# A change to a kernel

A Trainium2 kernel in raw Bass. Each change is traced through the code before it is run; then its result is given, and at the end why.

## The inputs

From the reference program:

~~~python
D_MODEL = 1024
BATCH = 1
SEQ = 256
DEPTH = 2
N_A_LAYERS = (DEPTH + 1) // 2
N_B_LAYERS = DEPTH // 2
DIFF_HEAD_DIM = 64
DIFF_V_DIM = 2 * DIFF_HEAD_DIM
DIFF_HEADS = D_MODEL // DIFF_V_DIM
MOBA_HEAD_DIM = 64
MOBA_HEADS = D_MODEL // MOBA_HEAD_DIM
MOBA_BLOCK = 256
MOBA_TOPK = 3
D_FF = 4 * D_MODEL
REL_BUCKETS = 32
REL_MAX_DIST = 128
REL_HEADS = 2 * DIFF_HEADS
Q_BLOCK = 128
DEEPNORM_ALPHA = (2 * DEPTH) ** 0.25
DEEPNORM_BETA = (8 * DEPTH) ** -0.25
LN_EPS = 1e-5
DEPTH_2 = 1
RET_HEADS = 4
RET_DK = 256
RET_DV = 256
RET_CHUNK = 128
MLA_HEADS = 8
MLA_NOPE = 128
MLA_ROPE = 64
MLA_V = 128
MLA_Q_LORA = 384
MLA_KV_LORA = 256
ATTN_BLOCK = 128
ROPE_THETA = 10000.0
N_GROUPS = 4
EXPERTS_PER_GROUP = 8
TOP_K = 2
D_EXPERT = 256
EPS = 1e-6
RET_QK_W = RET_HEADS * RET_DK
RET_V_W = RET_HEADS * RET_DV
MLA_V_W = MLA_HEADS * MLA_V
SPLITS = [RET_QK_W, RET_QK_W, RET_V_W, RET_V_W, MLA_Q_LORA, MLA_KV_LORA, MLA_ROPE, D_MODEL, D_MODEL]
IN_W = sum(SPLITS)
def setup_inputs(seed=0):
    out = dict(first_inputs(seed))
    for name, value in second_inputs(seed + 1).items():
        if name != "x":
            out[name + "_2"] = value
    return out
def setup_inputs(seed=0):
    import zlib
    import numpy as np
    out = dict(_drawn_inputs(seed))
    spreads = {}
    factors = {'lam_a': 8.0,
     'subln_a': 7.066,
     'b_ada_2': 2.784,
     'norm1_2': 6.261,
     'norm2_2': 4.839,
     'q_norm_2': 8.0,
     'kv_norm_2': 8.0,
     'b_grp_2': 6.046,
     'b_exp_2': 5.93,
     'final_norm_2': 2.834}
    for name, (base, spread) in spreads.items():
        noise = np.random.default_rng([zlib.crc32(name.encode()), seed]).standard_normal(out[name].shape)
        drawn = base * np.exp(spread * noise) if base else spread * noise
        out[name] = __import__('jax').numpy.asarray(drawn.astype(out[name].dtype))
    for name, factor in factors.items():
        out[name] = (out[name] * factor).astype(out[name].dtype)
    return out
~~~

## The kernel

This version passes the check below. Parts that the changes do not touch are left out, as marked.

~~~python
import math
from contextlib import ExitStack
import numpy as np
import concourse.bass as bass
from concourse import mybir
D = 1024
KT = D // 128
SEQ = 256
QT = SEQ // 128
D_FF = 4096
PAIRS = D_FF // 256
RING = 4
# ... lines 13 to 18 left out
EXPERTS = 32
SLOTS = 32
ROUNDS = SEQ // SLOTS
QUADS = EXPERTS // 4
CHUNKS = ROUNDS * QUADS
# ... lines 24 to 26 left out
EPS = 1e-6
# ... lines 28 to 80 left out
def program(nc, A):
# ... lines 82 to 84 left out
    with ctx:
        def sb(name, shape, dt=f32):
            return ctx.enter_context(nc.sbuf_tensor(name, shape, dt))
# ... lines 88 to 98 left out
        h_tm = sb("h_tm", [128, QT, D])
# ... lines 100 to 107 left out
        q_t = sb("q_t", [128, KT, SEQ])
# ... lines 109 to 111 left out
        mod = sb("mod", [128, 6144])
        stage = sb("stage", [128, 2, 1024])
        rows = sb("rows", [128, 2, 1024])
        rows_g, rows_b = rows[:, 0, :], rows[:, 1, :]
        pe_rope = rows[:, :, :].rearrange("p a b -> p (a b)")[:, 0:1536].rearrange("p (a t) -> p a t", a=6)
        late_mask = rows[:, 1, 512:896]
        with nc.sbuf_tensor("chunk_tabs", [128, 8 + 72], i32) as chunk_tabs:
            tabs = chunk_tabs
# ... lines 120 to 128 left out
        st6 = sb("st6", [128, 8, 2, 6])
        mv = sb("mv", [128, 8, 2])
        sv = sb("sv", [128, 8])
        sr = sb("sr", [128, 8])
        rstd = sb("rstd", [128, 8])
# ... lines 134 to 149 left out
        bias = big[:, 0:4096].rearrange("p (h k) -> p h k", h=16)
# ... lines 151 to 168 left out
        def carve(part, *dims):
            size = math.prod(dims)
# ... lines 171 to 180 left out
        hid_e = carve(0, 256)
        silu_e = carve(0, 256)
        turned = carve(0, 512)
        y_hi, y_lo = (x_lo[:, 4 * i:4 * i + 4, :].rearrange("p (a b) t -> p a (b t)", a=2) for i in range(2))
        place_t = hid_hi[:, 0, 0, :]
        w3_first = [stage[:, :, :].rearrange("p a b -> p (a b)"), mod[:, 0:2048], big[:, 0:2048], big[:, 2048:4096]]
        w2_slots = [big[:, 4096:6144], v_tm[:, :, :].rearrange("p a b -> p (a b)"), mod[:, 2048:4096],
                    o_tm[:, :, :].rearrange("p a b -> p (a b)")]
        upto = carve(1, QUADS, QUADS)
        steps_of = carve(1, QUADS, ROUNDS)
# ... lines 191 to 194 left out
        passed = mod[:, 4096:4672].rearrange("p (i s) -> p i s", s=QUADS)
        w3_other = [(q_t[:, :, :].rearrange("p a b -> p (a b)"),), (h_tm[:, :, :].rearrange("p a b -> p (a b)"),),
                   (rows[:, :, :].rearrange("p a b -> p (a b)"),), (mod[:, 4096:5120], w3_half[:, :])]
# ... lines 198 to 204 left out
        gates, picked, posn = (carve(1, QT, EXPERTS) for _ in range(3))
        w_rt = carve(1, KT, 36)
        now = sb("now", [128, 8])
        gate_now = sb("gate_now", [128, 8])
# ... lines 209 to 214 stand in the diff
            return [(slice(4 * half, 4 * half + 4), slice(q * 128, (q + 1) * 128)) for half in range(2)
                    for q in range(QT)]
        def halves_of_tiles():
            return [(slice(4 * half, 4 * half + 4), slice(q * 128, (q + 1) * 128)) for q in range(QT)
# ... lines 219 to 221 left out
        def head_banks(c):
            return pp[:, :, :] if c >= 6 else acc[:, 2 * (c % 2):2 * (c % 2) + 2, :]
        def head_bank(c, m):
            return head_banks(c)[:, m, :]
        acc = ctx.enter_context(nc.psum_tensor("acc", [128, 4, 512], f32))
        pp = ctx.enter_context(nc.psum_tensor("pp", [128, 2, 512], f32))
        tp = ctx.enter_context(nc.psum_tensor("tp", [128, 2, 512], f32))
        ret_bank = [acc[:, i, :] for i in (0, 2, 1, 3)]
        up_bank, turn_bank, y_bank = pp[:, 0, :], pp[:, 1, :], (tp[:, 0, :], tp[:, 1, :])
        def sem(name):
            return ctx.enter_context(nc.semaphore(name))
# ... lines 233 to 236 left out
        S = {n: sem(n) for n in """
            w_used half_used hi_ready lo_ready xf_ready x_split xh_ready part_ready tile_ready sq_done late_in mask_in consts_in x_in relb_in vec_in lam_in onehot_in rowsg_in rowsb_in small_in badd_in
            relb_set vecrow_set bias_mm bias_copied bias_dram bias_in vec_mm vec_done
            tp_ready tp_done tp_split v_done q_done k_done sc_ready nmax_ready exp_done attw_ready o_ready o_done
            oms_done osq_ready osq_rstd o_scaled ln_stat ln_rstd ln_out h_done relu_done hid_ready
            dve_chain pool_chain lam_ready lam_exp c_silu ada_step ada_done mod_mm mod_done modc_done
            lat_copied lat_stat lat_rstd lat_done rq_done rk_done uqr_in ukv_in ukv_used kpe_done uq_ready uq_done vmla_done
# ... lines 244 to 251 stand in the diff
            return w[kt * 128:(kt + 2) * 128, cols].rearrange("(k p) n -> p k n", p=128)
        def w_cols(w, cols):
            return w[:, cols].rearrange("(k p) n -> p k n", p=128)
        def raw_half(b, k):
# ... lines 256 to 278 left out
        def _(sp):
            def load(b, src, at=0):
                n = src.shape[1] * src.shape[2]
                if b >= RING:
                    old = b - RING
                    if is_split(old):
                        sp.wait_ge(S["lo_ready"], half_index(old, 1) + 1)
                    else:
                        sp.wait_ge(S["w_used"], whole_index(old) + 1)
                dst = ring[:, slot_of(b), 0:n].rearrange("p (k n) -> p k n", k=src.shape[1])
                sp.dma_start(dst, src).then_inc(w_full[slot_of(b)], 16)
            def cols(a, n):
                return slice(a, a + n)
            sp.dma_start(consts[:, :], A["consts"]).then_inc(S["consts_in"], 16)
            sp.dma_start(h_tm[:, :, :], A["x"][0, :, :].rearrange("(q p) n -> p q n", p=128)).then_inc(S["x_in"], 16)
            for layer in range(2):
# ... lines 295 to 314 left out
                for j in range(PAIRS):
# ... lines 316 to 318 left out
                    if layer == 1 and j == 4:
                        for x in range(2):
                            sp.dma_start(ukv[x], A["w_ukv_2"][0, 128 * x:128 * x + 128, :]).then_inc(S["ukv_in"], 16)
# ... lines 322 to 339 left out
            w2 = A["w2_2"][0, :, :, :, :].rearrange("g e (p k) n -> (g e) p k n", p=128)
            def load_part(dst, src, done):
                sp.dma_start(dst.rearrange("p (k n) -> p k n", k=src.shape[1]), src).then_inc(done, 16)
# ... lines 343 to 351 left out
            for b, w, c in ((B_RV, w_in, 2048), (B_RG, w_in, 3072), (B_GR, w_in, 4800), (B_GM, w_in, 5824),
                            (B_RO, A["w_ret_o_2"][0, :, :], 0), (B_MO, A["w_mla_o_2"][0, :, :], 0)):
                for i in range(4):
                    half, k = divmod(i, 2)
                    load(b + i, w[512 * k:512 * k + 512, cols(c + 512 * half, 512)].rearrange("(k p) n -> p k n", p=128))
                    if b + i == B_GR + 1:
                        sp.wait_ge(S["st_ready"], 4)
                        load_w3(0, 0)
                    elif b + i == B_RO + 2:
                        sp.wait_ge(S["yret_ready"], QT)
                        load_w3(0, 2)
                    elif b + i == B_MO + 1:
                        sp.wait_ge(S["xh_ready"], 20)
                        load_w3(0, 1)
            for i in range(4):
                load(B_WO + i, w_row_tiles(A["w_out_2"][0, :, :], 2 * i, cols(0, D)))
                if i == 1:
                    sp.wait_ge(S["ret_merged"], 2 * QT)
                    load_w3(0, 3)
            sp.wait_ge(S["mla_merged"], 2 * QT)
            load_w2(0, 0)
            for i in range(4):
                sp.wait_ge(S["lo_ready"], half_index(B_WO + i, 1) + 1)
                load_w1(0, slot_of(B_WO + i))
            sp.wait_ge(S["half_used"], half_index(B_WO + 3, 1) + 1)
# ... lines 377 to 379 left out
            sp.wait_ge(S["u_done"], QT)
            sp.wait_ge(S["lg_ready"], 1)
# ... lines 382 to 385 left out
            sp.wait_ge(S["tables_done"], 1)
            load_w3(1, 3)
            sp.wait_ge(S["res_in"], 1)
            load_w3(1, 1)
            sp.wait_ge(S["trips_ready"], 1)
            for s in range(1, QUADS):
                done = sp.value_load(tabs[0:1, s - 1:s], min_val=1, max_val=CHUNKS)
                if s + 1 < QUADS:
                    sp.wait_ge(S["w1_used"], done)
                    for e in range(4):
                        load_w1(s + 1, e)
                sp.wait_ge(S["w2_used"], done)
                if s + 1 < QUADS:
                    for e in range(4):
                        load_w2(s, e)
# ... lines 401 to 410 stand in the diff
                .then_inc(S["gain_in"], 16)
            for i in range(2 * QT):
                q, half = divmod(i, 2)
                cols = slice(512 * half, 512 * half + 512)
                sp.wait_ge(S["out_ready"], i + 1)
                sp.dma_start(A["out"][0, q * 128:(q + 1) * 128, cols], h_tm[:, q, cols]).then_inc(S["out_stored"], 16)
            sp.wait_ge(S["out_stored"], 32 * QT)
        @block.gpsimd
        def _(pool):
            n = [0]
            def link(ins):
                n[0] += 1
                ins.then_inc(S["pool_chain"], 1)
# ... lines 424 to 433 left out
            pool.dma_start(lam_rows, bass.AP(A["lam_a"].tensor, 0, [[0, 128], [1, 256]])).then_inc(S["lam_in"], 16)
# ... lines 435 to 439 left out
            link(pool.memset(mod[:, :], 0.0))
            pool.dma_start(mod[0:1, :], A["b_ada_2"]).then_inc(S["badd_in"], 16)
            pool.wait_ge(S["bias_dram"], 16)
            t = A["bias_dram"].tensor
            for a in range(GROUPS):
                src = bass.AP(t, 127 + (512 - RUN) * a, [[512 - 1, RUN], [COPIES * 512, 16], [1, 256]])
                pool.dma_start(bias[RUN * a:RUN * a + RUN, :, :], src).then_inc(S["bias_in"], 16)
# ... lines 447 to 481 left out
            pool.memset(turned, 0.0).then_inc(S["turned_done"], 1)
            pool.wait_ge(S["turned_done"], 1)
# ... lines 484 to 486 left out
            pool.tensor_copy(y_lo[:, 0, :], turned).then_inc(S["y0_low"], 1)
            pool.tensor_copy(y_lo[:, 1, :], turned).then_inc(S["y1_low"], 1)
        @block.tensor
        def _(pe):
# ... lines 491 to 669 left out
            def attention(layer):
# ... lines 671 to 711 left out
                def heads(g, count):
                    if layer == 0:
                        pe.wait_ge(S["o_scaled"], count)
# ... lines 715 to 1075 left out
            def gather(half):
                for j in range(4):
                    f = slice(512 * half + 128 * j, 512 * half + 128 * j + 128)
                    for q in range(QT):
                        last = pe.matmul(y_bank[half][:, 128 * j:128 * j + 128], u_tm[:, q, f], sel[:, q, :],
                                         start=(q == 0), stop=(q == 1))
                last.then_inc(S["xe_ready"], 1)
            busy(1, tp[:, 0, :])
            pe.wait_ge(S["u_done"], QT)
            pe.wait_ge(S["sel_ready"], 1)
            gather(0)
# ... lines 1087 to 1098 stand in the diff
                        last = pe.matmul(up_bank[32 * e:32 * e + 32, 256 * part:256 * part + 256],
                                         xe[:, kt, 32 * e:32 * e + 32], weight(e, slice(256 * kt, 256 * kt + 256)),
                                         start=(kt == 0), stop=(kt == KT - 1))
                return last
            def turn_chunk(i):
                pe.wait_ge(S["gsel_ready"], i + 1)
                pe.wait_ge(S["hid_done"], i + 1)
                for f in range(2):
                    pe.transpose(turn_bank[:, 128 * f:128 * f + 128], hid_e[:, 128 * f:128 * f + 128], ident)
                for q in range(QT):
                    last = pe.transpose(turn_bank[:, 256 + 128 * q:384 + 128 * q], gsel[:, q, :], ident)
                last.then_inc(S["turn_ready"], 1)
            def down_part(half, f):
                for e in range(4):
                    last = pe.matmul(y_bank[half][32 * e:32 * e + 32, :],
                                     turned[:, 128 * f + 32 * e:128 * f + 32 * e + 32],
                                     w2_slots[e][:, 1024 * f + 512 * half:1024 * f + 512 * half + 512],
# ... lines 1116 to 1122 left out
            chunks = 0
            for s in range(QUADS):
                begun, chunks = chunks, pe.value_load(tabs[0:1, s:s + 1], min_val=s + 1, max_val=CHUNKS)
                pe.wait_ge(w1_in[s % 2], 64 * (s // 2 + 1))
                with pe.Fori(begun, chunks) as i:
                    pe.wait_ge(S["xe_done"], i * 2 + 2)
                    up(0, lambda e, cols: w1_slots[:, 4 * (s % 2) + e, cols]).then_inc(S["w1_used"], 1)
                    pe.wait_ge(w3_in[s % 2], (80 if s % 2 else 64) * (s // 2 + 1))
                    up(1, lambda e, cols: third(s, e, cols)).then_inc(S["w3_used"], 1)
                    pe.wait_ge(S["sel_ready"], i + 2)
                    pe.wait_ge(S["y0_low"], i + 1)
                    gather(0)
                    combine(0)
                    pe.wait_ge(S["y1_low"], i + 1)
                    combine(1)
                    turn_chunk(i)
                    gather(1)
                    pe.wait_ge(S["w2_full"], 64 * s + 64)
                    pe.wait_ge(S["turned_done"], i + 2)
                    if s + 1 < QUADS:
                        pe.wait_ge(S["xe_done"], i * 2 + 3)
                        for f in range(2):
                            last = down_part(0, f)
                        last.then_inc(S["y0_ready"], 1)
                        pe.wait_ge(S["xe_done"], i * 2 + 4)
                        for f in range(2):
                            last = down_part(1, f)
                        last.then_inc(S["w2_used"], 1)
                    else:
                        pe.wait_ge(S["xe_done"], i * 2 + 4)
                        for half in range(2):
# ... lines 1154 to 1165 stand in the diff
            def copied(dsts, scales=None, shifts=None):
                g = groups[0]
                groups[0] += 1
                act.wait_ge(S["tp_ready"], g + 1)
                off = 0
                for i, dst in enumerate(dsts):
# ... lines 1172 to 1175 left out
                    if scales is None:
                        last = act.activation(dst, src, ACT.Copy)
                    elif shifts is None:
                        last = act.activation(dst, src, ACT.Identity, scale=scales[i])
                    else:
                        last = act.activation(dst, src, ACT.Identity, scale=scales[i], bias=shifts[i])
                    off += n
                last.then_inc(S["tp_done"], 1)
            def to_feature_major(dst, scale=None, shift=None, fast=True):
                for q in range(QT):
                    for half in range(2):
                        fs = range(4 * half, 4 * half + 4)
                        if scale is None:
                            copied([dst[:, 4 * half:4 * half + 4, q * 128:(q + 1) * 128]])
                        else:
                            copied([dst[:, f, q * 128:(q + 1) * 128] for f in fs], [scale(f) for f in fs],
                                   None if shift is None else [shift(f) for f in fs])
# ... lines 1193 to 1218 left out
            def high_part(b, k):
# ... lines 1220 to 1225 left out
                act.activation(shaped(high_half(b, k), raw), raw, ACT.Copy).then_inc(S["hi_ready"], 1)
# ... lines 1227 to 1240 left out
            act.activation(bias_rows, pp[0:16, 0, :], ACT.Copy).then_inc(S["bias_copied"], 1)
            high(B_ATT[0] + 1)
            def exps(n, b):
                act.wait_ge(S["nmax_ready"], n + 1)
                for m in range(2):
                    for q in range(QT):
                        cols = slice(0, 128) if q == 0 else slice(128, 384)
                        last = act.activation(prob[:, b, m, cols], prob[:, b, m, cols], ACT.Exp,
                                              bias=nmax[:, b, 2 * q + m:2 * q + m + 1],
                                              accum_out=esum[:, b, 2 * q + m:2 * q + m + 1])
                last.then_inc(S["exp_done"], 1)
            def attention(layer):
                b = B_ATT[layer]
                high(b + 2, n=2)
                if layer == 0:
                    act.wait_ge(S["vec_mm"], 1)
                    act.activation(vec[:, :], pp[:, 1, 0:128], ACT.Copy).then_inc(S["vec_done"], 1)
# ... lines 1258 to 1281 left out
                def squares(c):
                    if layer == 0:
                        act.wait_ge(S["o_done"], c + 1)
                        for q in range(QT):
                            last = act.activation(lam_rows[:, 128 * q:128 * q + 128],
                                                  o_tm[:, q, 128 * c:128 * c + 128], ACT.Square,
                                                  accum_out=head_ms[:, q, c:c + 1])
# ... lines 1289 to 1292 left out
                def heads_root(first, last, count):
                    if layer == 0:
                        act.wait_ge(S["osq_ready"], count)
                        act.activation(head_rstd[:, :, first:last], head_ms[:, :, first:last], ACT.Sqrt)\
                            .then_inc(S["osq_rstd"], 1)
                scale = lam_s[:, 1:2] if layer == 0 else None
# ... lines 1299 to 1338 left out
            def norm_root(i, q):
                act.wait_ge(S["ln_stat"], QT * i + q + 1)
                act.activation(rstd[:, q:q + 1], sr[:, q:q + 1], ACT.Sqrt).then_inc(S["ln_rstd"], 1)
# ... lines 1342 to 1369 left out
            def half_out(half, dst, function, done):
                for q in range(QT):
                    act.activation(dst[:, q, 512 * half:512 * half + 512], acc[:, 2 * q + half, :], function)\
                        .then_inc(done, 1)
# ... lines 1374 to 1376 left out
            def mod_rows(part):
                for half in range(2):
                    at = 2048 + 1024 * part + 512 * half
                    act.wait_ge(S["mod_mm"], 2 * part + half + 2)
                    act.activation(mod[:, at:at + 512], pp[:, half, :], ACT.Copy).then_inc(S["mod_done"], 1)
# ... lines 1382 to 1388 left out
            def mixer_root(q):
                act.wait_ge(S["r_stat"], q + 1)
                act.activation(rstd[:, 2 + q:3 + q], sr[:, 2 + q:3 + q], ACT.Sqrt).then_inc(S["r_rstd"], 1)
# ... lines 1392 to 1399 left out
            act.wait_ge(S["r_rstd"], 1)
            act.activation(o_tm[:, 0, :], h_tm[:, 0, :], ACT.Identity, scale=rstd[:, 2:3]).then_inc(S["r_row0"], 1)
# ... lines 1402 to 1418 left out
            act.activation(rstd[:, 0:4], sr[:, 0:4], ACT.Sqrt).then_inc(S["lat_rstd"], 1)
# ... lines 1420 to 1426 left out
            for pair in range(4):
                act.wait_ge(S["uq_ready"], pair + 1)
                act.activation(qn_t[:, 2 * pair:2 * pair + 2, :].rearrange("p a b -> p (a b)"), pp[:, pair % 2, :],
                               ACT.Copy).then_inc(S["uq_done"], 1)
            act.wait_ge(S["uq_done"], 6)
            for pair in range(4):
                act.wait_ge(S["uq_ready"], 6 + pair + 1)
                act.activation(kn_t[:, 2 * pair:2 * pair + 2, :].rearrange("p a b -> p (a b)"), pp[:, pair % 2, :],
                               ACT.Copy).then_inc(S["uq_done"], 1)
# ... lines 1436 to 1462 left out
            for h in range(4):
                act.wait_ge(S["y_ready"], h + 1)
                act.activation(o_tm[:, :, 256 * h:256 * h + 256], ret_bank[h].rearrange("p (a b) -> p a b", a=2),
                               ACT.Copy).then_inc(S["y_done"], 1)
            act.wait_ge(S["hn_stat"], 1)
            act.activation(rstd[:, :], sr[:, :], ACT.Sqrt).then_inc(S["hn_rstd"], 1)
# ... lines 1469 to 1509 left out
            def router_root(q):
                act.wait_ge(S["r_stat"], 2 + q + 1)
                act.activation(rstd[:, q:q + 1], sr[:, q:q + 1], ACT.Sqrt).then_inc(S["r_rstd"], 1)
            def router_turned(q):
                for half in range(2):
                    copied([q_t[:, 4 * half:4 * half + 4, q * 128:(q + 1) * 128]])
            act.activation(warm[:, :], rstd[:, 0:1], ACT.Sqrt)
# ... lines 1517 to 1520 left out
            act.activation(modc[:, 0, :], acc[:, 0, 0:8], ACT.Copy).then_inc(S["cols_done"], 1)
# ... lines 1522 to 1525 left out
            act.activation(brow[0:1, 0:36], acc[0:1, 1, 0:36], ACT.Copy).then_inc(S["crow_done"], 1)
            act.wait_ge(S["crow_mm"], 2)
            act.activation(lg_shift, pp[:, 0, 64:100], ACT.Copy).then_inc(S["crow_done"], 1)
            act.wait_ge(S["lg_max"], 1)
            for q in range(QT):
                last = act.activation(group_exp[:, q, :], lg_groups[:, q, :], ACT.Exp, bias=group_top[:, q:q + 1],
                                      accum_out=group_sum[:, q:q + 1])
# ... lines 1533 to 1535 left out
            def take_gathered(half):
                act.activation(xe[:, 4 * half:4 * half + 4, 0:128], y_bank[half].rearrange("p (a b) -> p a b", a=4),
                               ACT.Copy).then_inc(S["xe_done"], 1)
            for half in range(2):
                act.wait_ge(S["xe_ready"], half + 1)
# ... lines 1541 to 1555 stand in the diff
                act.activation(y_hi[:, 0, :].rearrange("p (a b) -> p a b", a=4), y_f[0], ACT.Copy)\
                    .then_inc(S["y0_done"], 1)
# ... lines 1558 to 1567 stand in the diff
            def link(ins):
                n[0] += 1
                ins.then_inc(S["dve_chain"], 1)
                dve.wait_ge(S["dve_chain"], n[0])
            def column(name, i=0):
# ... lines 1573 to 1579 left out
            def split_plain(scale=None, parts=None, count=4, out=x_pair, order=halves_of_tiles()):
                at = plain[0] % 4
                for place in (order[at:at + count] if parts is None else map(quarter, parts)):
# ... lines 1583 to 1587 left out
                    if scale is None:
                        last = dve.tensor_tensor(lo, src, hi, ALU.subtract)
                    else:
                        last = dve.scalar_tensor_tensor(lo, src, scale, hi, ALU.mult, ALU.subtract)
# ... lines 1592 to 1650 left out
            def attention(layer):
# ... lines 1652 to 1661 left out
                def second(c):
                    b = c % 2
                    dve.wait_ge(S["exp_done"], 8 * layer + c + 1)
                    if layer == 1:
                        dve.reciprocal(rsum[:, b, :], esum[:, b, :]).then_inc(S["attw_ready"], 1)
# ... lines 1667 to 1696 left out
                if layer == 0:
# ... lines 1698 to 1700 left out
                    dve.tensor_reduce(lam_s[:, 0:2], lam_t[:, :, :], AX.X, ALU.add).then_inc(S["lam_ready"], 1)
# ... lines 1702 to 1709 left out
                def heads_stat(first, last):
                    if layer == 0:
# ... lines 1712 to 1714 left out
                        dve.reciprocal(ms, ms).then_inc(S["osq_ready"], 1)
                def heads_scale(first, last, count):
                    if layer == 0:
                        dve.wait_ge(S["osq_rstd"], count)
                        for q in range(QT):
                            o3 = o_tm[:, q, 128 * first:128 * last].rearrange("p (h d) -> p h d", d=128)
                            r = head_rstd[:, q, first:last].unsqueeze(2).to_broadcast([128, last - first, 128])
                            ins = dve.tensor_tensor(o3, o3, r, ALU.mult)
                        ins.then_inc(S["o_scaled"], 1)
                scale = lam_s[:, 1:2] if layer == 0 else None
# ... lines 1725 to 1762 left out
            def gain_rows(count):
                dve.wait_ge(S["rowsg_in"], 16 * count)
                dve.wait_ge(S["rowsb_in"], 16 * count)
# ... lines 1766 to 1771 left out
                dve.wait_ge(S["h_done"], count)
            def row_stats(q, src, eps, done, rms=False):
# ... lines 1774 to 1783 left out
                dve.reciprocal(sr[:, q:q + 1], sv[:, q:q + 1]).then_inc(done, 1)
# ... lines 1785 to 1796 left out
            def tile_stat(q):
                link(dve.bn_aggr(mv[:, q, :], st6[:, q, :, :].rearrange("p a b -> p (a b)")))
                link(dve.tensor_scalar(sv[:, q:q + 1], mv[:, q, 1:2], LN_EPS, None, ALU.add))
                dve.reciprocal(sr[:, q:q + 1], sv[:, q:q + 1]).then_inc(S["ln_stat"], 1)
# ... lines 1801 to 1859 left out
            def last_norm(q):
# ... lines 1861 to 1863 left out
                dve.scalar_tensor_tensor(h_tm[:, q, :], o_tm[:, q, :], rstd[:, q:q + 1], rows_b,
                                         ALU.mult, ALU.add).then_inc(S["rows_ready"], 1)
# ... lines 1866 to 1871 left out
            def mixer_stat(q):
# ... lines 1873 to 1875 left out
                dve.reciprocal(sr[:, 2 + q:3 + q], sv[:, at]).then_inc(S["r_stat"], 1)
# ... lines 1877 to 1890 left out
            dve.wait_ge(S["r_rstd"], 2)
            dve.tensor_scalar(o_tm[:, 1, :], h_tm[:, 1, :], rstd[:, 3:4], None, ALU.mult).then_inc(S["r_out"], 1)
            split_input(3)
            low(B_C + 1, n=5)
            def rotate(out1, out2, bank, cos, sin, done, count, tmp):
# ... lines 1896 to 1901 left out
                dve.tensor_tensor(out2, a[:, 1, :], b[:, 0, :], ALU.add).then_inc(done, 1)
                dve.wait_ge(done, count)
# ... lines 1904 to 1917 left out
            dve.reciprocal(sr[:, 0:4], sv[:, 0:4]).then_inc(S["lat_stat"], 1)
# ... lines 1919 to 1940 left out
            def second(c):
                dve.wait_ge(S["exp_done"], 16 + c + 1)
                dve.reciprocal(rsum[:, c % 2, :], esum[:, c % 2, :]).then_inc(S["attw_ready"], 1)
# ... lines 1944 to 1998 left out
            dve.reciprocal(sr[:, :], sv[:, :]).then_inc(S["hn_stat"], 1)
# ... lines 2000 to 2055 left out
            def residual(q):
                bank = acc[:, 2 * q:2 * q + 2, :].rearrange("p a b -> p (a b)")
                link(dve.tensor_tensor(o_tm[:, q, :], bank, mod[:, 2048:3072], ALU.mult))
                dve.tensor_tensor(h_tm[:, q, :], h_tm[:, q, :], o_tm[:, q, :], ALU.add).then_inc(S["res_ready"], 1)
# ... lines 2060 to 2064 left out
            def scale(q):
                dve.wait_ge(S["res_ready"], q + 1)
                dve.tensor_tensor(o_tm[:, q, :], h_tm[:, q, :], mod[:, 4096:5120], ALU.mult).then_inc(S["m_ready"], 1)
            def shift(q):
                by_row, by_tile = "p (j k) -> p j k", "p (k j) -> p j k"
                dve.wait_ge(S["m_ready"], q + 1)
                dve.wait_ge(S["r_rstd"], 2 + q + 1)
                dve.scalar_tensor_tensor(u_tm[:, q, :].rearrange(by_tile, k=KT), o_tm[:, q, :].rearrange(by_row, k=KT),
                                         rstd[:, q:q + 1], mod[:, 3072:4096].rearrange(by_row, k=KT),
                                         ALU.mult, ALU.add).then_inc(S["u_done"], 1)
            def router_stat(q):
# ... lines 2076 to 2078 left out
                dve.reciprocal(sr[:, q:q + 1], sv[:, at]).then_inc(S["r_stat"], 1)
# ... lines 2080 to 2137 left out
            def select():
                dve.tensor_tensor(by_slot(sel), iota[:, 1:SLOTS + 1].unsqueeze(1).to_broadcast([128, 8, SLOTS]),
                                  now[:, :].unsqueeze(2).to_broadcast([128, 8, SLOTS]), ALU.is_equal)\
                    .then_inc(S["sel_ready"], 1)
# ... lines 2142 to 2148 left out
            link(dve.scalar_tensor_tensor(steps_of, most.unsqueeze(2).to_broadcast([128, QUADS, ROUNDS]), 1.0,
                                          limits.unsqueeze(1).to_broadcast([128, QUADS, ROUNDS]), ALU.max, ALU.is_gt))
            link(dve.tensor_reduce(counts, steps_of, AX.X, ALU.add))
            link(dve.tensor_tensor(steps_of, upto, counts.unsqueeze(1).to_broadcast([128, QUADS, QUADS]), ALU.mult))
            ends, quad_f = tabs_f[:, 0:8], tabs_f[:, 8:80]
            link(dve.tensor_reduce(ends, steps_of, AX.X, ALU.add))
            every_end = ends.unsqueeze(1).to_broadcast([128, 72, QUADS])
            link(dve.tensor_tensor(passed, iota.unsqueeze(2).to_broadcast([128, 72, QUADS]), every_end, ALU.is_ge))
            link(dve.tensor_reduce(quad_f, passed, AX.X, ALU.add))
            link(dve.tensor_scalar(quad_f, quad_f, float(QUADS - 1), None, ALU.min))
            dve.tensor_copy(tabs[:, :], tabs_f).then_inc(S["trips_ready"], 1)
            link(dve.tensor_tensor(passed, passed, every_end, ALU.mult))
            link(dve.tensor_reduce(base_f, passed, AX.X, ALU.max))
            dve.tensor_tensor(shift_f, iota, base_f, ALU.subtract).then_inc(S["tables_done"], 1)
            dve.wait_ge(S["tables_done"], 1)
# ... lines 2164 to 2166 left out
            dve.reciprocal(group_sum, group_sum)
            link(dve.tensor_scalar(first_gate, ratio, 1.0, None, ALU.add))
            dve.tensor_tensor(group_one, group_one, of_tiles(group_sum), ALU.mult)
            link(dve.reciprocal(first_gate, first_gate))
            link(dve.tensor_tensor(first_gate, first_gate, chosen, ALU.mult))
            link(dve.tensor_tensor(second_gate, first_gate, ratio, ALU.mult))
            dve.tensor_tensor(first_at, first_at, of_groups(first_gate), ALU.mult)
            link(dve.tensor_tensor(second_at, second_at, of_groups(second_gate), ALU.mult))
            link(dve.tensor_tensor(gates.rearrange(of_expert, e=8), first_at, second_at, ALU.add))
            link(dve.tensor_copy(of_tile(gate_now), gates[:, :, 0:4]))
# ... lines 2177 to 2188 stand in the diff
                    .then_inc(S["dve_chain"], 1)
# ... lines 2190 to 2239 stand in the diff
    pos = np.arange(SEQ, dtype=f)
    def rope(dim, copies):
        inv = (f(10000.0) ** (-np.arange(0, dim, 2, dtype=f) / f(dim))).astype(f)
        angle = pos[None, :] * inv[:, None]
# ... lines 2244 to 2285 left out
~~~

## The check

Each version is built for the chip and then run in the instruction-level simulator with its race detector on. The run must end, and the outputs must be finite and agree with the reference within bounds. A version can fail by a data race, a semaphore race, a deadlock, NaN or inf, wrong values, a read of memory that it has not written, or a refusal by the build. The simulator fills memory that was never written with NaN and refuses most reads of bytes that still belong to an earlier tile.

## Change 1, to the kernel above

~~~diff
--- before.py
+++ after.py
@@ -209,6 +209,8 @@
         slot_gate = sb("slot_gate", [128, 1])
         warm = sb("warm", [128, 1])
         squares = scr[:, 0, 0:1024]
+        places = turned[:, 256:512]
+        squares_f = q_t[:, 0:2, :].rearrange("p a b -> p (a b)")
         y_f = [k_t[:, 4 * half:4 * half + 4, 128:256] for half in range(2)]
         x_pair = x_hi, x_lo
         def tiles_of_halves():
@@ -244,8 +246,8 @@
             rv_done sret_ready st_ready y_ready y_done hn_stat hn_rstd rg_done gr_done yret_ready ret_merged gm_done
             mla_taken mla_merged out_stored out_ready
             r_stat r_rstd rows_ready r_row0 r_out res_ready m_ready sq2_done u_done cols_mm cols_done crow_mm crow_done lg_ready lg_max lg_exp lg_m2 lg_e2 mask_ready pos_ready trips_ready
-            sel_ready gsel_ready xe_ready xe_done w1_used res_in tables_done w3_used w2_used w2_full w2_rest gain_in silu_done hid_done turn_ready turned_done y0_ready y0_scaled y1_scaled y0_done y1_done y0_low y1_low
-            sums_ready final_chain
+            sel_ready gsel_ready xe_ready xe_done w1_used res_in tables_done w3_used w2_used w2_full w2_rest w2_last gain_in silu_done hid_done turn_ready turned_done y0_ready y0_scaled y1_scaled y0_done y1_done y0_low y1_low
+            sums_ready squared root_ready places_set gained
             """.split()}
         block = ctx.enter_context(nc.Block())
         def w_row_tiles(w, kt, cols):
@@ -401,10 +403,10 @@
                     sp.wait_ge(S["w3_used"], done)
                     for e in range(4):
                         load_w3(s + 1, e)
-            for f in range(2):
+            for f, at, size, done in ((0, 0, 1024, "w2_full"), (1, 0, 512, "w2_rest"), (1, 512, 512, "w2_last")):
                 for e in range(4):
-                    load_part(w2_slots[e][:, 1024 * f:1024 * f + 1024], w2[4 * QUADS - 4 + e, :, f:f + 1, :],
-                              S["w2_rest" if f else "w2_full"])
+                    load_part(w2_slots[e][:, 1024 * f + at:1024 * f + at + size],
+                              w2[4 * QUADS - 4 + e, :, f:f + 1, at:at + size], S[done])
             done = sp.value_load(tabs[0:1, QUADS - 1:QUADS], min_val=QUADS, max_val=CHUNKS)
             sp.wait_ge(S["w3_used"], done)
             sp.dma_start(rows_b, bass.AP(A["final_norm_2"].tensor, 0, [[0, 128], [1, 1024]]))\
@@ -1087,12 +1089,11 @@
             gather(1)
             residual_in(1).then_inc(S["res_in"], 1)
             pe.wait_ge(S["trips_ready"], 1)
-            def combine(half, stop=False, tiles=range(QT)):
-                for q in tiles:
+            def combine(half):
+                for q in range(QT):
                     for y in (y_hi, y_lo):
-                        last = pe.matmul(acc[:, 2 * q + half, :], place_t[:, 128 * q:128 * q + 128], y[:, half, :],
-                                         start=False, stop=stop and y is y_lo)
-                return last
+                        pe.matmul(acc[:, 2 * q + half, :], place_t[:, 128 * q:128 * q + 128], y[:, half, :],
+                                  start=False, stop=False)
             def up(part, weight):
                 for kt in range(KT):
                     for e in range(4):
@@ -1154,12 +1155,14 @@
                             down_part(half, 0)
                         pe.wait_ge(S["w2_rest"], 64)
                         down_part(0, 1).then_inc(S["y0_ready"], 1)
+                        pe.wait_ge(S["w2_last"], 64)
                         down_part(1, 1).then_inc(S["w2_used"], 1)
-            pe.wait_ge(S["y0_low"], chunks + 1)
-            combine(0, stop=True).then_inc(S["sums_ready"], 1)
-            pe.wait_ge(S["y1_low"], chunks + 1)
-            for q in range(QT):
-                combine(1, stop=True, tiles=[q]).then_inc(S["sums_ready"], 1)
+            pe.wait_ge(S["places_set"], 1)
+            for half in range(2):
+                pe.wait_ge(S["y0_scaled" if half == 0 else "y1_scaled"], chunks)
+                for q in range(QT):
+                    pe.matmul(acc[:, 2 * q + half, :], places[:, 128 * q:128 * q + 128], y_f[half],
+                              start=False, stop=True).then_inc(S["sums_ready"], 1)
         @block.scalar
         def _(act):
             groups = [0]
@@ -1541,15 +1544,19 @@
                 take_gathered(half)
             act.wait_ge(S["trips_ready"], 1)
             chunks = act.value_load(tabs[0:1, 7:8], min_val=QUADS, max_val=CHUNKS)
-            with act.Fori(0, chunks) as i:
-                act.wait_ge(S["w3_used"], i + 1)
+            def silu_of(done):
+                act.wait_ge(S["w3_used"], done)
                 act.activation(silu_e, up_bank[:, 0:256], ACT.Silu).then_inc(S["silu_done"], 1)
-                act.wait_ge(S["xe_ready"], i * 2 + 3)
-                take_gathered(0)
-                act.wait_ge(S["turn_ready"], i + 1)
+            def turned_of(done):
+                act.wait_ge(S["turn_ready"], done)
                 act.activation(turned[:, 0:256], turn_bank[:, 0:256], ACT.Copy)
                 act.activation(turned[:, 256:512], turn_bank[:, 256:512], ACT.Copy,
                                accum_out=slot_gate[:, 0:1]).then_inc(S["turned_done"], 1)
+            with act.Fori(0, chunks - 1) as i:
+                silu_of(i + 1)
+                act.wait_ge(S["xe_ready"], i * 2 + 3)
+                take_gathered(0)
+                turned_of(i + 1)
                 act.wait_ge(S["xe_ready"], i * 2 + 4)
                 take_gathered(1)
                 act.wait_ge(S["y0_scaled"], i + 1)
@@ -1558,10 +1565,28 @@
                 act.wait_ge(S["y1_scaled"], i + 1)
                 act.activation(y_hi[:, 1, :].rearrange("p (a b) -> p a b", a=4), y_f[1], ACT.Copy)\
                     .then_inc(S["y1_done"], 1)
-            act.activation(warm[:, :], slot_gate[:, :], ACT.Sqrt)
-            for q in range(QT):
-                act.wait_ge(S["r_stat"], 4 + q + 1)
-                act.activation(rstd[:, q:q + 1], sr[:, q:q + 1], ACT.Sqrt).then_inc(S["r_rstd"], 1)
+            silu_of(chunks)
+            act.wait_ge(S["xe_ready"], chunks * 2 + 1)
+            take_gathered(0)
+            turned_of(chunks)
+            act.wait_ge(S["xe_ready"], chunks * 2 + 2)
+            take_gathered(1)
+            act.activation(warm[:, :], rstd[:, 0:1], ACT.Sqrt)
+            def final_squares(half, q):
+                act.wait_ge(S["sums_ready"], 2 * half + q + 1)
+                act.activation(squares_f, acc[:, 2 * q + half, :], ACT.Square, accum_out=sv[:, 2 * half + q:2 * half + q + 1])\
+                    .then_inc(S["squared"], 1)
+            def final_root(q):
+                act.wait_ge(S["squared"], 3 + q)
+                act.wait_ge(S["r_stat"], 5)
+                act.activation(rstd[:, q:q + 1], sv[:, 2 + q:3 + q], ACT.Sqrt, scale=1.0 / D, bias=sv[:, 4 + q:5 + q])\
+                    .then_inc(S["root_ready"], 1)
+            final_squares(0, 0)
+            final_squares(0, 1)
+            final_squares(1, 0)
+            final_root(0)
+            final_squares(1, 1)
+            final_root(1)
         @block.vector
         def _(dve):
             n = [0]
@@ -2177,12 +2202,25 @@
             dve.wait_ge(S["trips_ready"], 1)
             chunks = dve.value_load(tabs[0:1, 7:8], min_val=QUADS, max_val=CHUNKS)
             base = n[0]
-            with dve.Fori(0, chunks) as i:
-                quad = dve.value_load(tabs[0:1, bass.ds(i + 9, 1)], min_val=0, max_val=QUADS - 1)
-                dve.wait_ge(S["sel_ready"], i + 1)
+            by_half, by_part = "p (j k) -> p j k", "p (k j) -> p j k"
+            def gates_of(done):
+                dve.wait_ge(S["sel_ready"], done)
                 dve.tensor_tensor(by_slot(gsel), by_slot(sel), gate_now[:, :].unsqueeze(2).to_broadcast([128, 8, SLOTS]),
                                   ALU.mult).then_inc(S["gsel_ready"], 1)
-                dve.wait_ge(S["gsel_ready"], i + 1)
+                dve.wait_ge(S["gsel_ready"], done)
+            def hidden_of(done):
+                dve.wait_ge(S["silu_done"], done)
+                dve.tensor_tensor(hid_e.rearrange(by_part, k=2), silu_e.rearrange(by_half, k=2),
+                                  up_bank[:, 256:512].rearrange(by_half, k=2), ALU.mult).then_inc(S["hid_done"], 1)
+            def scaled_of(half, done):
+                dve.wait_ge(S["y0_ready" if half == 0 else "w2_used"], done)
+                last_row = mod[:, 5120 + 512 * half:5632 + 512 * half].rearrange("p (a b) -> p a b", a=4)
+                dve.scalar_tensor_tensor(y_f[half], y_bank[half].rearrange("p (a b) -> p a b", a=4),
+                                         slot_gate[:, 0:1], last_row, ALU.mult, ALU.mult)\
+                    .then_inc(S[f"y{half}_scaled"], 1)
+            with dve.Fori(0, chunks - 1) as i:
+                quad = dve.value_load(tabs[0:1, bass.ds(i + 9, 1)], min_val=0, max_val=QUADS - 1)
+                gates_of(i + 1)
                 dve.tensor_copy(of_tile(gate_now), gates[:, :, bass.ds(quad * 4, 4)])
                 dve.tensor_tensor(of_tile(now), posn[:, :, bass.ds(quad * 4, 4)],
                                   shift_f[:, bass.ds(i + 1, 1)].unsqueeze(2).to_broadcast([128, QT, 4]), ALU.subtract)\
@@ -2190,50 +2228,45 @@
                 dve.wait_ge(S["dve_chain"], i + (base + 1))
                 dve.wait_ge(S["xe_ready"], i * 2 + 2)
                 select()
-                dve.wait_ge(S["silu_done"], i + 1)
-                by_row, by_part = "p (j k) -> p j k", "p (k j) -> p j k"
-                dve.tensor_tensor(hid_e.rearrange(by_part, k=2), silu_e.rearrange(by_row, k=2),
-                                  up_bank[:, 256:512].rearrange(by_row, k=2), ALU.mult).then_inc(S["hid_done"], 1)
+                hidden_of(i + 1)
                 dve.wait_ge(S["turned_done"], i + 2)
                 dve.tensor_scalar(place_t, turned[:, 256:512], 0.0, None, ALU.is_gt)
                 for half in range(2):
-                    dve.wait_ge(S["y0_ready" if half == 0 else "w2_used"], i + 1)
-                    last_row = mod[:, 5120 + 512 * half:5632 + 512 * half].rearrange("p (a b) -> p a b", a=4)
-                    dve.scalar_tensor_tensor(y_f[half], y_bank[half].rearrange("p (a b) -> p a b", a=4),
-                                             slot_gate[:, 0:1], last_row, ALU.mult, ALU.mult)\
-                        .then_inc(S[f"y{half}_scaled"], 1)
+                    scaled_of(half, i + 1)
                     dve.wait_ge(S[f"y{half}_done"], i + 1)
                     dve.tensor_tensor(y_lo[:, half, :].rearrange("p (a b) -> p a b", a=4), y_f[half],
                                       y_hi[:, half, :].rearrange("p (a b) -> p a b", a=4), ALU.subtract)\
                         .then_inc(S[f"y{half}_low"], 1)
+            gates_of(chunks)
+            dve.wait_ge(S["xe_ready"], chunks * 2)
+            select()
+            hidden_of(chunks)
+            dve.wait_ge(S["turned_done"], chunks + 1)
+            dve.tensor_scalar(places, places, 0.0, None, ALU.is_gt).then_inc(S["places_set"], 1)
+            scaled_of(0, chunks)
+            scaled_of(1, chunks)
             dve.wait_ge(S["gain_in"], 16)
-            fin = [0]
-            def flink(ins):
-                fin[0] += 1
-                ins.then_inc(S["final_chain"], 1)
-                dve.wait_ge(S["final_chain"], fin[0])
-            def final_half(q, half):
-                dve.wait_ge(S["sums_ready"], 1 if half == 0 else 2 + q)
-                return dve.bn_stats(st6[:, q, half, :], acc[:, 2 * q + half, :])
-            def final_stats(q):
-                flink(final_half(q, 1))
-                flink(dve.bn_aggr(mv[:, q, :], st6[:, q, :, :].rearrange("p a b -> p (a b)")))
-                flink(dve.scalar_tensor_tensor(sv[:, q:q + 1], mv[:, q, 0:1], mv[:, q, 0:1], mv[:, q, 1:2],
-                                               ALU.mult, ALU.add))
-                flink(dve.tensor_scalar(sv[:, q:q + 1], sv[:, q:q + 1], EPS, None, ALU.add))
-                dve.reciprocal(sr[:, q:q + 1], sv[:, q:q + 1]).then_inc(S["r_stat"], 1)
+            def final_gain(half, q):
+                dve.wait_ge(S["sums_ready"], 2 * half + q + 1)
+                cols = slice(512 * half, 512 * half + 512)
+                return dve.tensor_tensor(h_tm[:, q, cols], acc[:, 2 * q + half, :], rows_b[:, cols], ALU.mult)
             def final_rows(q):
-                dve.wait_ge(S["r_rstd"], 4 + q + 1)
+                dve.wait_ge(S["root_ready"], q + 1)
+                dve.reciprocal(sr[:, q:q + 1], rstd[:, q:q + 1]).then_inc(S["r_stat"], 1)
+                dve.wait_ge(S["r_stat"], 6 + q)
                 for half in range(2):
                     cols = slice(512 * half, 512 * half + 512)
-                    dve.scalar_tensor_tensor(h_tm[:, q, cols], acc[:, 2 * q + half, :], rstd[:, q:q + 1],
-                                             rows_b[:, cols], ALU.mult, ALU.mult).then_inc(S["out_ready"], 1)
-            final_half(0, 0)
-            final_half(1, 0)
-            final_stats(0)
-            final_stats(1)
-            final_rows(0)
-            final_rows(1)
+                    dve.tensor_scalar(h_tm[:, q, cols], h_tm[:, q, cols], sr[:, q:q + 1], None, ALU.mult)\
+                        .then_inc(S["out_ready"], 1)
+            for q in range(QT):
+                final_gain(0, q)
+            dve.wait_ge(S["squared"], QT)
+            dve.tensor_scalar(sv[:, 4:6], sv[:, 0:2], 1.0 / D, EPS, ALU.mult, ALU.add).then_inc(S["r_stat"], 1)
+            for q in range(QT):
+                final_gain(1, q).then_inc(S["gained"], 1)
+            dve.wait_ge(S["gained"], QT)
+            for q in range(QT):
+                final_rows(q)
 def constant_tables():
     f = np.float32
     t = {"ident": np.eye(128, dtype=f)}
~~~

### Trace

1. Hunks in order.
 - New views: `places = turned[:, 256:512]`; `squares_f`, which is 512 columns of `q_t`.
 - Semaphores: `w2_last squared root_ready places_set gained` added, `final_chain` dropped.
 - SP: the last quad's f=1 rows of w2 load as two column halves, on `w2_rest` and `w2_last`.
 - PE: `combine` loses its stop and tiles options; `w2_last` wait added; the final combine becomes four matmuls from `places` and `y_f` into acc banks 0, 2, 1, 3.
 - ACT: loop cut to `chunks - 1`, last chunk peeled; then Square sums into `sv` and Sqrt into `rstd`.
 - DVE: loop cut and peeled the same way; the final norm uses `final_gain`, `sv[:, 4:6]`, `sr`, `h_tm`.

2. SP loads. `w2[.., :, f:f+1, at:at+size]` is [128, 1, size], and the destination is `1024 * f + at`, of width size. For f=1, columns 1024..1535 go on `w2_rest` and 1536..2047 on `w2_last`, four DMAs each, so 64 and 64. `down_part(0, 1)` reads 1024..1535 after `w2_rest` 64, and `down_part(1, 1)` reads 1536..2047 after `w2_last` 64. The f=0 tuple is whole and still adds 64 to `w2_full`, so the wait of 64*7+64 = 512 is unchanged. Each piece is complete before its reader.

3. Does the peeled DVE chunk keep its counts? Take chunks = 8, where the loop runs i = 0..6. The initial select makes `sel_ready` 1. Trip 0 waits 1 and raises it to 2; trip 3 waits 4; trip 6 waits 7 and leaves 8. `gates_of(8)` waits 8, making `gsel_ready` 8. The tail then waits `xe_ready` 16, which is two initial gathers plus seven PE chunks of two. `select()` makes `sel_ready` 9, and PE at i=7 waits i+2 = 9. The chain closes without a cycle.

4. Is `gate_now` right for the last chunk? Trip 6 loads `i + 9` = 15, the entry for chunk 7, and writes `gate_now` and `now` after `gates_of(7)`. The copy precedes the `now` write, whose `dve_chain` increment is waited for, so the tail reads settled values. The tail's `select()` rewrites the same `sel` from unchanged `now`. PE gathers valid but unused rows with it. `gsel` was already finished, since `gates_of` waits on `gsel_ready`.

5. ACT for chunks = 8. Loop trips 0..6 wait `w3_used` 1..7, `xe_ready` 3..15 and 4..16, and `turn_ready` 1..7. The tail waits `w3_used` 8, `xe_ready` 17, `turn_ready` 8, `xe_ready` 18. PE at i=7 produces 17 and 18, and waits `xe_done` 16 and 18, which the tail's two `take_gathered` calls supply. `turned_done` reaches 1+8 = 9, matching PE's i+2 and the DVE's `chunks + 1`. `slot_gate` is rewritten only after `y1_scaled` 7, waited for in trip 6.

6. PE's `y0_low`: Pool gives 1 and the DVE gives 7, total 8. PE at i=7 waits 8 and combines chunk 6 with `place_t` of chunk 6. Chunk 7 is combined only by the final four matmuls. Nothing is counted twice or dropped.

7. Does the in-place `places` write disturb `turned`? `down_part` reads columns `128 * f + 32 * e` up to 255, and `places` begins at 256. PE waits `places_set` before using `places` as stationary. Layout: slots on partitions, tokens on columns, the layout `place_t` has. `y_f[half]` carries slots on partitions and 512 features, gated and scaled by `last_row`.

8. `y_f` hazards. The tail's `scaled_of(0)` overwrites `y_f[0]`; its ACT reader finished before `y0_done` 7, waited for in trip 6, and likewise `y1_done`. Its PE reader waits `y0_scaled` and `y1_scaled` at `chunks`. `xe` gathers write columns 0:128 of each tile if `xe` lies in `k_t`; `y_f` is 128:256.

9. Operand legality of the new matmul. `turned` already multiplies `w2_slots` in `down_part`, so it is a matmul operand beside the DMA-loaded f32 weights. `y_f` is the unsplit source of `y_hi` and `y_lo`; the line declaring `k_t` is left out, though `sb` defaults to f32. The moving AP is [128, 4, 128] against an output [128, 512]: 512 columns in one bank, strides within the partition. Whether the builder wants equal rank is not shown; the element counts agree.

10. Final sums. `sums_ready` 1..4 are banks 0, 2, 1, 3. `final_squares(half, q)` waits 2*half+q+1: (0,0)→1, (0,1)→2, (1,0)→3, (1,1)→4. They fill `sv` columns 0, 1, 2, 3. `final_gain` uses the same indices.

11. Norm arithmetic. After `squared` 2 the DVE sets `sv[:, 4:6]` to sum/D + EPS. ACT's root q waits `squared` 3+q and `r_stat` 5, then computes sqrt(sv[2+q]/D + sv[4+q]). That is the root of the mean square plus EPS over 1024 columns. `r_stat` stood at 4, as the removed wait `4 + q + 1` implies, so 5 means the new write. The reciprocals raise it to 6 and 7, matched by `6 + q`. Values agree with the old norm.

12. Cycle in the tail? ACT's root 0 needs `r_stat` 5, which needs `sums_ready` 2 and `squared` 2, both earlier in ACT's order. The DVE's rows need `root_ready` and `gained` 2. No instruction waits on a later one.

13. Memory in the tail. `squares_f` overlays q_t, the last odd quad's w3 slot; `sums_ready` follows every `up`. Successive Square outputs overwrite each other and are never read; ACT is FIFO. `h_tm`, another w3 slot, is written after `sums_ready`. Its gained values are read after `gained` 2, which trails all four gains. `rows_b` is gated by `gain_in`. The warm Sqrt reads `rstd`, written by earlier roots. Stores wait `out_ready` in q, half order, the order of `final_rows`.

14. Do ACT and DVE meet in a bank? `final_squares(0, 0)` and `final_gain(0, 0)` both wait only `sums_ready` 1 and both read acc bank 0, all quadrants. The Trainium skill on PSUM says even reads by two engines collide there. Nothing orders them. They are two reads, so no bytes are contested; whether this simulator's detector raises a read-read bank meeting is not settled by the printed lines. This stays open as a risk.

15. PE against the readers: while bank 0 is read PE writes banks 2, 1, 3, a different bank each time. No write meets a read.

16. Weighing. Counts, values and buffer lifetimes all close. Two doubts remain: the read-read meeting in acc banks (step 14), first in rank, and the moving operand's rank (step 9). The riskiest new access is PE's read of `places` and `y_f`, closed by `pe.wait_ge(S["places_set"], 1)` and the `y0_scaled`/`y1_scaled` waits. The forecast is a pass, with a bank conflict as the likeliest alternative.

Verdict before the run: it passes the check (chance of passing: 70 in 100).

### Result

The version failed with a data race.

~~~text
PsumBankConflict: PSUM bank conflict (core 0): Activation READ(acc) and the earlier DVE READ(acc) both use PSUM bank 0, partitions 0-31, and nothing orders them: the earlier instruction is DVE instruction #1065 and engine Activation is only synchronized with DVE instructions through #1063.
Prior Instruction I-11553 : DVE TensorTensor wait:S[sums_ready]>=1 out=[dt.float32@h_tm_set:[[2048, 128], [1, 512]]] in=[dt.float32@acc_set:[[2048, 128], [1, 512]], dt.float32@rows_set+1024:[[2048, 128], [1, 512]]] op=AluOpType.mult 
Current Instruction I-9267 : ACT Activation wait:S[sums_ready]>=1 out=[dt.float32@q_t_set:[[2048, 128], [1, 512]], dt.float32@sv_set:[[8, 128], [1, 1]]] in=[dt.float32@acc_set:[[2048, 128], [1, 512]], 0, 1, 0] func=ActivationFunctionType.Square  update:S[squared]++1
~~~

## Trying a fix

Step 14 found this: DVE #1065, a `final_gain` multiply, and ACT's `final_squares` both read acc bank 0 after only `sums_ready` 1; DVE is known through #1063. All four banks need an order, supplied by `squared` in `final_gain`, since ACT already counts each bank there.

~~~diff
--- before.py
+++ after.py
@@ -2249,4 +2249,5 @@
             def final_gain(half, q):
                 dve.wait_ge(S["sums_ready"], 2 * half + q + 1)
+                dve.wait_ge(S["squared"], 2 * half + q + 1)
                 cols = slice(512 * half, 512 * half + 512)
                 return dve.tensor_tensor(h_tm[:, q, cols], acc[:, 2 * q + half, :], rows_b[:, cols], ALU.mult)
~~~

`squared` reaches 1, 2, 3, 4 for banks 0, 2, 1, 3, the same order as the gains, so each DVE read follows ACT's read of that bank. The new risk is a cycle: `squared` 4 follows `final_root(0)`, which needs `r_stat` 5, but that needs only `squared` 2 and precedes the half 1 gains. A hidden fault elsewhere in the tail remains possible, for the run stopped at the first conflict; it weighs little. Chance of passing: 88 in 100.

The patched version failed with a data race.

~~~text
RaceCondition: Single-core race (core 0)
WRITE(q_t) without proper synchronization with prior op WRITE(q_t) which is Activation instruction #711, but this WRITE is only synchronized with Activation instructions through #709.
Prior Instruction I-9267 : ACT Activation wait:S[sums_ready]>=1 out=[dt.float32@q_t_set:[[2048, 128], [1, 512]], dt.float32@sv_set:[[8, 128], [1, 1]]] in=[dt.float32@acc_set:[[2048, 128], [1, 512]], 0, 1, 0] func=ActivationFunctionType.Square  update:S[squared]++1
Current Instruction I-9269 : ACT Activation wait:S[sums_ready]>=2 out=[dt.float32@q_t_set:[[2048, 128], [1, 512]], dt.float32@sv_set+1:[[8, 128], [1, 1]]] in=[dt.float32@acc_set+1024:[[2048, 128], [1, 512]], 0, 1, 0] func=ActivationFunctionType.Square  update:S[squared]++1
~~~

### A second try, on top of the first

The bank 0 conflict is gone, and a fault it hid now shows. The message sets ACT's `final_squares(0, 0)`, instruction #711, waiting `sums_ready` 1, against `final_squares(0, 1)`, waiting `sums_ready` 2. Both write all 512 columns of `squares_f`, the view of `q_t`, while ACT is known through #709 only. Step 13 trusted ACT's queue order, but `sums_ready` comes from PE and says nothing of the earlier Square's completion. The change's line `act.activation(squares_f, ...)` set this off. The later calls overwrite the same columns too, so each needs the previous Square finished. `squared` already counts them: calls 2, 3 and 4 have to wait 1, 2 and 3. One guarded wait in `final_squares` covers all three without more memory.

~~~diff
--- before.py
+++ after.py
@@ -1574,4 +1574,6 @@
             act.activation(warm[:, :], rstd[:, 0:1], ACT.Sqrt)
             def final_squares(half, q):
+                if half + q:
+                    act.wait_ge(S["squared"], 2 * half + q)
                 act.wait_ge(S["sums_ready"], 2 * half + q + 1)
                 act.activation(squares_f, acc[:, 2 * q + half, :], ACT.Square, accum_out=sv[:, 2 * half + q:2 * half + q + 1])\
~~~

Each Square now starts after the previous one has raised `squared`, so the writes of `squares_f` are ordered, as are the increments that the DVE counts. No cycle arises, for each wait names an earlier ACT instruction. `rstd`, `sv`, `sr` and `h_tm` have waits on `squared`, `root_ready`, `r_stat` and `gained` between writer and reader. What remains is a race or a numeric error later in the tail, which no run has yet reached. Chance of passing: 86 in 100.

The patched version passed the check.

The run confirms both patches together: the tail reaches its end with sums in bounds; the patched version was not run on a chip. The first patch cures the bank meetings: DVE reads a bank only after ACT's Square of it. The second makes each Square await the last. Only calls 2 and 3 needed the new wait: call 4 already stood behind the wait for `squared` 3 in `final_root(0)`. Nothing reads `squares_f`, so the order of its writes changes no output; for those columns the second patch supplies only the order that the check asks for. The second run had the first wait alone; the second wait was never run without the first. Separate scratch columns per Square would be another way to end the overwriting of `squares_f`.

## Why change 1 failed

The rule is the Trainium skill's, on its PSUM page: two engines may not access one bank and quadrant together, reads included. In the kernel before the change only DVE read acc in the final norm, while ACT's roots read `sr` in SBUF, so no pair of readers existed.

The second fault has its own rule: off TensorE, the race detector counts two writes of the same bytes by one engine as ordered only when waits or an explicit drain put the later one after the earlier one's completion, directly or through another engine. PE's `sums_ready` does not follow ACT's Square, so a wait on it gives no such order. The old final norm had no ACT Square and so no shared scratch.

A chip is exposed to the first fault too: the page measures ScalarE-read with VectorE-read raising `PSUM_COLLISION`, colliding reads mostly returning wrong data.

The trace in hindsight. Step 14 found the exact pair and quoted the rule, then withdrew it: "They are two reads, so no bytes are contested; whether this simulator's detector raises a read-read bank meeting is not settled by the printed lines." The first half sets aside the page that the step had just cited, which counts reads against reads as collisions and says that colliding readers mostly get wrong data. The second half leaves the verdict to a doubt about the detector, although the page's rule already made the access a fault. Step 16 then ranked it as a risk below a pass. It should have led the forecast.

Step 13 passed over the second fault with "Successive Square outputs overwrite each other and are never read; ACT is FIFO." The second run shows that neither reason satisfies the check: four Squares share `squares_f`, and nothing in the failing version made the second or the third wait for the one before. Only the fourth was ordered, by the wait for `squared` 3 in `final_root(0)`. The reads that step 13 gates by `gained` and `gain_in` hold, and so does step 12, which looked for cycles alone.

Step 9's doubt about the moving operand's rank is no fault: the patched version passed with that operand as it stood. Step 5 has one slip that does not change its conclusion: the tail's two `take_gathered` calls raise `xe_done` to 17 and 18, while the 16 that PE waits for comes from the two initial gathers and the loop's seven trips.

To carry over. When a change gives a second engine its own read of a PSUM bank, look for an order between the two readers, by a wait on the other's increment or through another engine; without one, two reads in the same bank and quadrant are a bank conflict, whatever bytes they touch. Where one engine other than TensorE writes the same scratch twice, look for waits or an explicit drain that put the later write after the earlier one's completion, directly or through another engine; this check asks for that order even if nobody reads the scratch.
